# A change to a kernel

A Trainium2 kernel in Tile. Each change is traced through the code before it is run; then its result is given, and at the end why.

## The inputs

From the reference program:

~~~python
D_MODEL = 1024
BATCH = 1
SEQ = 256
DEPTH = 2
GRID_W = 64
CTX_LEN = 256
EPS = 1e-6
CONV_DIM = 512
CONV_K = 31
MLSTM_HEADS = 4
MLSTM_DIM = 1024
MLSTM_HEAD_DIM = MLSTM_DIM // MLSTM_HEADS
MLSTM_CHUNK = 64
M_INIT = -1e30
ATTN_HEADS = 8
ATTN_KV_HEADS = 2
ATTN_GROUP = ATTN_HEADS // ATTN_KV_HEADS
ATTN_HEAD_DIM = 64
ATTN_DIM = ATTN_HEADS * ATTN_HEAD_DIM
KV_DIM = ATTN_KV_HEADS * ATTN_HEAD_DIM
Q_BLOCK = 128
ROPE_THETA = 10000.0
D_FF = 2816
FFN_CONV_K = 3
N_BRANCH = 3
IN_SIZES = (2 * CONV_DIM, 3 * MLSTM_DIM, MLSTM_DIM, 4 * MLSTM_HEADS, ATTN_DIM, KV_DIM, KV_DIM, N_BRANCH * D_MODEL)
N_IN = sum(IN_SIZES)
HEAD_DIM = 64
ROT_DIM = HEAD_DIM // 4
ROPE_THETA_2 = 500000.0
DIFF_HEADS = 4
DIFF_VDIM = 2 * HEAD_DIM
SB_HEADS = 8
MOBA_HEADS = 8
MOBA_BLOCK = 256
MOBA_TOPK = 3
MOBA_Q_CHUNK = 64
FFN_DIM = 2816
NORM_EPS = 1e-6
DIFF_QK_W = DIFF_HEADS * 2 * HEAD_DIM
DIFF_W = DIFF_HEADS * DIFF_VDIM
SB_W = SB_HEADS * HEAD_DIM
MOBA_W = MOBA_HEADS * HEAD_DIM
def setup_inputs(seed=0):
    out = dict(first_inputs(seed))
    for name, value in second_inputs(seed + 1).items():
        if name != "x":
            out[name + "_2"] = value
    return out
def setup_inputs(seed=0):
    import zlib
    import numpy as np
    out = dict(_drawn_inputs(seed))
    spreads = {}
    factors = {'norm1_w': 4.37,
     'norm2_w': 4.007,
     'branch_gate_b': 8.0,
     'conv_dw_b': 3.169,
     'conv_ln_w': 6.954,
     'conv_ln_b': 5.573,
     'mlstm_norm_w': 8.0,
     'q_norm_w': 8.0,
     'k_norm_w': 8.0,
     'ffn_conv_b': 3.202,
     'diff_norm_g_2': 16.924,
     'g_ffn1_pre_2': 11.202,
     'g_ffn1_post_2': 22.498,
     'g_mix_post_2': 12.475,
     'g_ffn2_pre_2': 15.287,
     'g_ffn2_post_2': 30.911,
     'lam_q1_2': 2.833,
     'g_mix_pre_2': 3.004}
    for name, (base, spread) in spreads.items():
        noise = np.random.default_rng([zlib.crc32(name.encode()), seed]).standard_normal(out[name].shape)
        drawn = base * np.exp(spread * noise) if base else spread * noise
        out[name] = jnp.asarray(drawn.astype(out[name].dtype))
    for name, factor in factors.items():
        out[name] = (out[name] * factor).astype(out[name].dtype)
    return out
~~~

## The kernel

This version passes the check below. Parts that the changes do not touch are left out, as marked.

~~~python
import math
from contextlib import ExitStack, nullcontext
import numpy as np
import concourse.bass as bass
import concourse.tile as tile
from concourse import mybir
from concourse._compat import with_exitstack
import concourse._compat as _compat
def _warn_once_fixed(msg, *args, **kwargs):
    kwargs.pop("level", None)
    pass
_compat.warn_once_per_call_stack = _warn_once_fixed
_compat.log.warn_once_per_call_stack = _warn_once_fixed
try:
    import concourse.bass as _b
    _b.log.warn_once_per_call_stack = _warn_once_fixed
except Exception:
    pass
F32 = mybir.dt.float32
F32R = mybir.dt.float32r
AF = mybir.ActivationFunctionType
OP = mybir.AluOpType
AX = mybir.AxisListType
PSUM = bass.MemoryType.PSUM
P = 128
D = 1024
KD = D // P
DEPTH = 2
CTX = 256
SEQ = 256
TOK = CTX + SEQ
MH = 4
DFF = 2816
NF = DFF // P
EPS = 1e-6
WI_ORDER = 39
CH = 8
SP = 8
HALVES = np.arange(64).reshape(2, 32).T.reshape(-1)
FRONT = np.concatenate([np.arange(16).reshape(2, 8), np.arange(16, 64).reshape(8, 6).T]).T.reshape(-1)
def _chunks(n, size=CH):
    return [min(size, n - i) for i in range(0, n, size)]
ORDER = [(kind, h) for h in range(MH) for kind in "mc"]
# ... lines 44 to 65 left out
def _offsets(table, spec):
    o = 0
    for name, n in spec:
        table[name] = (o, n)
        o += n
    return o
# ... lines 72 to 77 left out
CST = {}
NCST = _offsets(CST, [
# ... lines 80 to 82 left out
def _blocks(w):
    k, n = w.shape[0] // P, w.shape[1] // P
    return w.reshape(k, P, n, P).transpose(2, 0, 1, 3)
def _fan(b, n):
    return np.concatenate([np.swapaxes(b[:n], 0, 1).reshape(-1, P, P), b[n:].reshape(-1, P, P)])
def _branch(wo, wg, group):
    both = [b.reshape(KD // group, -1, P, P) for b in (_blocks(wo), _blocks(wg))]
    return np.concatenate(both, axis=1)
def _pack(blocks, sizes):
    flat = blocks.reshape(-1, P, P)
    parts, i = [], 0
    for s in sizes:
        parts.append(flat[i:i + s].transpose(1, 0, 2).reshape(-1))
        i += s
    return np.concatenate(parts)
def _cols(v):
    return v.reshape(-1, P).transpose(1, 0)
# ... lines 100 to 102 left out
    def put(name, v):
        o, n = CST[name]
        c[:, o:o + n] = v
# ... lines 106 to 129 left out
def _layout(inp):
# ... lines 131 to 141 left out
    for l in range(DEPTH):
# ... lines 143 to 149 left out
        parts = [gates, ak[:, rows[:P]], av, aq[:, rows][:, head]]
# ... lines 151 to 174 left out
        p1.append(np.concatenate([
# ... lines 176 to 178 left out
            np.tile(a["q_norm_w"][l][HALVES], 2)[:, None], np.tile(a["k_norm_w"][l][HALVES], 2)[:, None],
# ... lines 180 to 193 left out
        parts = []
# ... lines 195 to 216 left out
class _Stream:
    def __init__(self, kb, ap, layer, sizes):
        self.kb = kb
        base = layer * sum(sizes) * P * P
        self.loads = []
        for s in sizes:
            self.loads.append((s, bass.AP(tensor=ap.tensor, offset=ap.offset + base, ap=[[s * P, P], [1, s * P]])))
            base += s * P * P
        self.raw, self.nraw, self.h, self.nh = None, 0, None, 0
    def take(self, width=1):
        if self.h is None or self.hp >= self.nh:
            if self.raw is None or self.rp >= self.nraw:
                self.nraw, src = self.loads.pop(0)
                self.raw, self.rp = self.kb.load(src, self.nraw * P), 0
            self.nh = min(SP, self.nraw - self.rp)
            self.h, self.l = self.kb.wsplit(self.raw[:, self.rp * P:(self.rp + self.nh) * P], self.nh * P)
            self.rp += self.nh
            self.hp = 0
        o = self.hp * P
        self.hp += width
        return self.h[:, o:o + width * P], self.l[:, o:o + width * P]
class _K:
    def __init__(self, ctx, tc, a):
        self.ctx, self.tc, self.nc, self.a = ctx, tc, tc.nc, a
        self.queues = {}
        self.extra, self.wturn = None, [0, 0]
        self.last_load = None
        self.nsplit, self.held = 0, None
        self.last_mm = None
        self.ada1 = False
    def act(self, out, in_, func, **kw):
        return self.nc.scalar.activation(out, in_, func, **kw)
    def stt(self, out, in0, s, in1, op0, op1):
        self.nc.vector.scalar_tensor_tensor(out, in0, s, in1, op0=op0, op1=op1)
    def tt(self, out, in0, in1, op):
        self.nc.vector.tensor_tensor(out, in0, in1, op=op)
    def ptt(self, out, in0, in1, op):
        self.nc.gpsimd.tensor_tensor(out, in0, in1, op=op)
    def ts(self, out, in0, s0, s1, op0, op1=None):
        if op1 is None:
            self.nc.vector.tensor_scalar(out, in0, s0, None, op0=op0)
        else:
            self.nc.vector.tensor_scalar(out, in0, s0, s1, op0=op0, op1=op1)
    def table(self, func):
        self.act(self.small(1), self.zeroc, func)
    def split(self, h, l, src):
        self.nc.scalar.copy(h, src)
        self.tt(l, src, h.bitcast(F32), OP.subtract)
    def more_weights(self, stack, name, raw, parts):
        self.extra = (stack.enter_context(self.tc.tile_pool(name=name, bufs=1)), raw, parts)
        stack.callback(setattr, self, "extra", None)
    def wslot(self, kind):
        both = [(self.wpool, 2 if kind else 3)]
        if self.extra:
            both.append((self.extra[0], self.extra[1 + kind]))
        i = self.wturn[kind] % sum(n for _, n in both)
        self.wturn[kind] += 1
        return both[0] if i < both[0][1] else both[1]
    def load(self, src, n):
        pool, bufs = self.wslot(0)
        raw = pool.tile([P, CH * P], F32, name="raw", bufs=bufs)
        self.last_load = self.nc.sync.dma_start(raw[:, :n], src).ins
        return raw
    def wsplit(self, raw, n):
        pool, bufs = self.wslot(1)
        h = pool.tile([P, SP * P], F32R, name="wh", bufs=bufs)
        l = pool.tile([P, SP * P], F32R, name="wl", bufs=bufs)
        self.nsplit += 1
        held = self.held and self.nsplit >= self.held[0]
        with self.tc.issue_after(self.held[1]) if held else nullcontext():
            self.split(h[:, :n], l[:, :n], raw)
        if held and self.nsplit > self.held[0] + 1:
            self.held = None
        return h, l
    def hold_splits(self, ins):
        self.held = self.nsplit + 2 + (self.extra[2] if self.extra else 0) - 0, ins.ins
    def warm(self, n):
        ps = self.aux(256)
        x = self.idle
        with self.tc.issue_after(self.last_mm) if self.last_mm else nullcontext():
            for _ in range(int(n)):
                self.last_mm = self.nc.tensor.matmul(ps[0:32], x, x[:, 0:1].to_broadcast([P, 256]), start=True, stop=True).ins
    def queue(self, name, interval, depth, *gens, early=True):
        q = self.queues.setdefault(name, {"credit": 0.0, "wait": [], "live": []})
        q["interval"], q["depth"] = interval, depth
        q["wait"] += [(g, early) for g in gens]
    def step(self, q):
        for item in list(q["live"]):
            if not self.run(item):
                q["live"].remove(item)
        if len(q["live"]) < q["depth"] and q["wait"]:
            item = q["wait"].pop(0)
            if self.run(item):
                q["live"].append(item)
    def run(self, item):
        gen, early = item
        with self.soon() if early else nullcontext():
            return next(gen, self) is not self
    def tick(self, us):
        for q in self.queues.values():
            if not q["wait"] and not q["live"]:
                q["credit"] = 0.0
                continue
            q["credit"] += us
            while q["credit"] >= q["interval"]:
                q["credit"] -= q["interval"]
                self.step(q)
    def flush(self, name):
        q = self.queues.get(name)
        while q and (q["wait"] or q["live"]):
            self.step(q)
    def lin(self, ps, st, xs, kt, cols=slice(None)):
        mm = self.nc.tensor.matmul
        xh, xl = xs
        for k in range(kt):
            h, l = st.take()
            mm(ps, h, xh[:, k, cols], start=k == 0, stop=False)
            mm(ps, h, xl[:, k, cols], start=False, stop=False)
            self.last_mm = mm(ps, l, xh[:, k, cols], start=False, stop=k == kt - 1).ins
        self.tick(kt * 3 * ps.shape[-1] / 2400.0)
    def lins(self, banks, st, xs, cols=slice(None)):
        mm = self.nc.tensor.matmul
        xh, xl = xs
        for k in range(KD):
            for bank in banks:
                for ps in bank:
                    h, l = st.take()
                    mm(ps, h, xh[:, k, cols], start=k == 0 and ps is bank[0], stop=False)
                    mm(ps, h, xl[:, k, cols], start=False, stop=False)
                    self.last_mm = mm(ps, l, xh[:, k, cols], start=False, stop=k == KD - 1 and ps is bank[-1]).ins
        self.tick(KD * 3 * sum(ps.shape[-1] for bank in banks for ps in bank) / 2400.0)
    def vmm(self, ps, xs, k, t0, w, start, stop):
        mm = self.nc.tensor.matmul
        xh, xl = xs[0][:, k, t0:t0 + P], xs[1][:, k, t0:t0 + P]
        mm(ps, xh, w[0], start=start, stop=False)
        mm(ps, xl, w[0], start=False, stop=False)
        mm(ps, xh, w[1], start=False, stop=stop)
    def mm3(self, o, w, x, start, stop):
        mm = self.nc.tensor.matmul
        mm(o, w[0], x[0], start=start, stop=False)
        mm(o, w[0], x[1], start=False, stop=False)
        mm(o, w[1], x[0], start=False, stop=stop)
    def banks(self, mm, aux):
        self.nmm, self.naux = mm, aux
        return self.tc.tile_pool(name="psum", bufs=1, space=PSUM)
    def mmt(self, n=512):
        t = self.psum.tile([P, 512], F32, name="mm", bufs=self.nmm)
        return t[:, :n]
    def tiles(self, n):
        t = self.mmt()
        return [t[:, i:i + n] for i in range(0, 512, n)]
    def aux(self, n=512):
        t = self.psum.tile([P, 512], F32, name="aux", bufs=self.naux)
        return t[:, :n]
    def tmp(self, n=512, name="t512", bufs=6):
        if name == "t512" and self.spare is not None:
            self.turn = (self.turn + 1) % (bufs + 1)
            if self.turn == 0:
                return self.spare.tile([P, 512], F32, name="spare", bufs=1)[:, :n]
        return self.tmpp.tile([P, 512], F32, name=name, bufs=bufs)[:, :n]
    def small(self, n, name="small"):
        t = self.smallp.tile([P, 16], F32, name=name, bufs=20)
        return t[:, :n]
    def pow_half(self, m):
        r = self.small(m.shape[-1])
        self.ptt(r, m, self.mhalf[:, :m.shape[-1]], OP.pow)
        return r
    def soon(self):
        return self.tc.high_priority(400)
    def token_sums(self, parts):
        nb = parts[0].shape[-1] // P
        pc = self.aux(nb)
        for i, ss in enumerate(parts):
            for b in range(nb):
                self.last_mm = self.nc.tensor.matmul(pc[:, b:b + 1], ss[:, b * P:(b + 1) * P], self.onec,
                                      start=i == 0 and b == 0, stop=i == len(parts) - 1 and b == nb - 1).ins
        return pc
    def spread(self, r):
        nb = r.shape[-1]
        pb = self.aux(nb * P)
        for b in range(nb):
            self.last_mm = self.nc.tensor.transpose(pb[:, b * P:(b + 1) * P], r[:, b:b + 1].to_broadcast([P, P]), self.ident).ins
        return pb
    def rstd(self, parts, inv, add=EPS):
        pc = self.token_sums(parts)
        m = self.small(pc.shape[-1])
        if isinstance(add, float):
            self.ts(m, pc, inv, add, OP.mult, OP.add)
        else:
            self.stt(m, pc, inv, add, OP.mult, OP.add)
        return self.pow_half(m), m
    def sumsq(self, tiles):
        n = tiles[0].shape[-1]
        ss = self.tmp(n, "ss", 2)
        for i, t in enumerate(tiles):
            if i == 0:
                self.act(ss, t, AF.Square)
            else:
                sq = self.tmp(n)
                self.act(sq, t, AF.Square)
                self.tt(ss, ss, sq, OP.add)
        return ss
    def setup(self):
        nc, tc, ctx, a = self.nc, self.tc, self.ctx, self.a
        c = self.cpool = ctx.enter_context(tc.tile_pool(name="cst", bufs=1))
        self.tmpp = ctx.enter_context(tc.tile_pool(name="tmp", bufs=2))
        self.spare = None
        self.smallp = ctx.enter_context(tc.tile_pool(name="small", bufs=2))
        self.wpool = ctx.enter_context(tc.tile_pool(name="w", bufs=1))
        cc = c.tile([P, 16], F32, name="cc")
        nc.scalar.dma_start(cc, a["cc"])
        self.cst1 = c.tile([P, NCST1], F32, name="cst1")
        self.consts(self.cst1, 0)
        self.p1 = c.tile([P, DEPTH * NPAR1], F32, name="p1")
        self.p2 = c.tile([P, DEPTH * NPAR2], F32, name="p2")
        self.mhalf = c.tile([P, 8], F32, name="mhalf")
        nc.gpsimd.memset(self.mhalf, -0.5)
        self.onec = self.ones[:, 0:1]
        self.selr = c.tile([P, 36], F32R, name="selr")
        self.idle = c.tile([P, 32], F32R, name="idle")
        self.zeroc = c.tile([P, 1], F32, name="zeroc")
        nc.gpsimd.memset(self.zeroc, 0.0)
        self.cpad = c.tile([P, KD, 32], F32, name="cpad")
        nc.gpsimd.memset(self.cpad, 0.0)
        for w in range(2):
            self.act(self.cpad[:, :, w], cc[:, w * 8:(w + 1) * 8], AF.Silu)
        self.mod = [c.tile([P, 48, 2], F32, name=f"mod{l}") for l in range(DEPTH)]
    def consts(self, tile_, first):
        n = tile_.shape[-1]
        for name, (o, w) in CST.items():
            if first <= o < first + n:
                setattr(self, name, tile_[:, o - first:o - first + w])
    def load_x(self):
        self.xx, xc = self.x_tiles(F32)
        self.x = (xc, self.xx)
        self.nc.sync.dma_start(self.xx, self.a["xT"][1])
        self.nc.sync.dma_start(xc, self.a["xT"][0])
    def x_tiles(self, ty):
        return self.cpool.tile([P, KD, SEQ], ty, name="xx"), self.xp.tile([P, KD, CTX], ty, name="xc")
    def load_consts(self):
        nc = self.nc
        nc.scalar.dma_start(self.cst1, self.a["cst"][:, :NCST1])
        nc.scalar.copy(self.selr, self.sel)
        nc.scalar.copy(self.idle, self.ident[:, 0:32])
        nc.scalar.dma_start(self.p1, self.a["par1"])
        nc.scalar.dma_start(self.p2, self.a["par2"])
    def par(self, l, name):
        o, n = PAR1[name]
        return self.p1[:, l * NPAR1 + o:l * NPAR1 + o + n]
    def par2(self, l, name):
        o, n = PAR2[name]
        return self.p2[:, l * NPAR2 + o:l * NPAR2 + o + n]
    def half_params(self):
        self.bgh, self.cwh, self.lnwh, self.lnbh, self.mnwh = [], [], [], [], []
        for l in range(DEPTH):
            for lst, name in ((self.bgh, "bgb"), (self.cwh, "cw"), (self.lnwh, "lnw"), (self.lnbh, "lnb"),
                              (self.mnwh, "mnw")):
                t = self.par(l, name)
                self.ts(t, t, 0.5, None, OP.mult)
                lst.append(t)
    def ada_group(self, l, g, pool, bufs=1):
        nc = self.nc
        ps = self.aux()
        for k, c in [(k, c) for k in range(KD) for c in range(2)]:
            src = self.a["ada"][l, k * P:(k + 1) * P, g * 2048:(g + 1) * 2048].rearrange("p (j c n) -> p j c n", j=4, c=2)
            raw = pool.tile([P, 4, 256], F32, name="araw", bufs=bufs)
            with self.tc.issue_after(self.last_load) if bufs == 1 else nullcontext():
                nc.sync.dma_start(raw, src[:, :, c, :])
            for j in range(4):
                nc.tensor.matmul(ps[32 * j:32 * j + 32, c * 256:(c + 1) * 256], self.cpad[:, k, :], raw[:, j, :],
                                 start=k + c == 0, stop=k + c == KD)
            if k < KD - 1 or c == 0:
                yield
        s = self.tmp()
        nc.scalar.copy(s, ps)
        yield
        pt = self.aux()
        for i in range(4):
            nc.tensor.transpose(pt[:, i * P:(i + 1) * P], s[:, i * P:(i + 1) * P], self.ident)
        ptv = pt.rearrange("p (i j r) -> p i j r", i=4, j=4)
        for j in range(4):
            o = 16 * g + 4 * j
            b = self.par(l, "adab")[:, o:o + 4]
            self.tt(self.mod[l][:, o:o + 4, :], ptv[:, :, j, 0:2], b[:, :, None].to_broadcast([P, 4, 2]), OP.add)
    def mod_scale(self, l, part, wname, name):
        s = self.cpool.tile([P, KD, 2], F32, name=name)
        m = self.mod[l][:, part * 8:(part + 1) * 8, :]
        w = self.par(l, wname)
        self.stt(s, m, 1.0, w[:, :, None].to_broadcast([P, KD, 2]), OP.add, OP.mult)
        return s
    def token_scale(self, parts, warm=True):
        if warm:
            self.warm(5)
        with self.soon():
            r, _ = self.rstd(parts, 1.0 / D)
        if warm:
            self.warm(9)
        with self.soon():
            rb = self.spread(r)
        if warm:
            self.warm(18)
        return rb
    def modnorm(self, l, scale, part_shift, segs, xs, rb):
        shift = self.mod[l][:, part_shift * 8:(part_shift + 1) * 8, :]
        with self.soon():
            for k in range(KD):
                nq = 256 * len(segs)
                v, w = self.tmp(nq), self.tmp(nq)
                for i, s in enumerate(segs):
                    c = slice(i * 256, (i + 1) * 256)
                    sc, sh = scale[:, k, 1 - s:2 - s], shift[:, k, 1 - s:2 - s]
                    self.tt(v[:, c], self.x[s][:, k, :], rb[:, c], OP.mult)
                    j = self.act(xs[0][:, k, c], v[:, c], AF.Identity, scale=sc, bias=sh)
                    if k == 6:
                        self.hold_splits(j)
                    self.nc.gpsimd.tensor_scalar(w[:, c], v[:, c], sc, sh, op0=OP.mult, op1=OP.add)
                self.tt(xs[1][:, k, :nq], w, xs[0][:, k, :nq].bitcast(F32), OP.subtract)
    def square(self, n, segs, parts):
        nq = 256 * len(segs)
        sq = self.tmp(nq, "ss", 2) if n in (0, KD - 1) else self.tmp(nq)
        for i, s in enumerate(segs):
            self.act(sq[:, i * 256:(i + 1) * 256], self.x[s][:, n, :], AF.Square)
        if n == 0 or n == KD - 1:
            parts.append(sq)
        else:
            self.ptt(parts[0], parts[0], sq, OP.add)
    def block1(self, l, parts):
        tc = self.tc
        segs = [0, 1] if l == 0 else [1]
        nq = 256 * len(segs)
        st = {k: _Stream(self, self.a["a_" + k], l, STREAMS1[k]) for k in STREAMS1}
        with ExitStack() as lay:
            if l == 0:
                ada = lay.enter_context(tc.tile_pool(name="ada", bufs=1))
            else:
                self.spare, self.turn = lay.enter_context(tc.tile_pool(name="spare", bufs=1)), 0
                lay.callback(setattr, self, "spare", None)
            xp = lay.enter_context(tc.tile_pool(name=f"xn{l}", bufs=1))
            xs = (xp.tile([P, KD, TOK], F32R, name="xh"), xp.tile([P, KD, TOK], F32R, name="xl"))
            with ExitStack() as ph:
                if l == 0:
                    rb = self.token_scale(parts, False)
                    with tc.tile_pool(name="ada0", bufs=1) as ap:
                        for _ in self.ada_group(0, 0, ap, 16):
                            pass
                else:
                    self.more_weights(ph, f"wm{l}", 0, 1)
                    rb = self.token_scale(parts)
                    if not self.ada1:
                        with tc.tile_pool(name="ada1", bufs=1) as ap:
                            for g in range(3):
                                for _ in self.ada_group(1, g, ap, 16):
                                    pass
                self.modnorm(l, self.mod_scale(l, 1, "n1", f"sc1_{l}"), 0, [0, 1], xs, rb)
                if l == 0 or not self.ada1:
                    self.half_params()
                    self.setup2()
                if l == 0:
                    self.queue("ada", 5.4, 1, self.ada_group(0, 1, ada), self.ada_group(0, 2, ada))
                parts = self.mixers(l, st, xs, segs, nq)
                self.flush("ada")
            with ExitStack() as ph:
                self.more_weights(ph, f"wf{l}", 2, 2)
                if l == 0:
                    self.ada1 = True
                    self.queue("ada", 7.0, 1, *[self.ada_group(1, g, ada) for g in range(3)])
                self.table(AF.Silu)
                self.modnorm(l, self.mod_scale(l, 4, "n2", f"sc2_{l}"), 3, segs, xs, self.token_scale(parts))
                parts = self.conv_ffn(l, st, xs, segs, nq)
                self.flush("ada")
                return parts
    def residual(self, ps, n, gate, l, segs, parts=None):
        g = self.mod[l][:, gate * 8:(gate + 1) * 8, :]
        for i, s in enumerate(segs):
            x = self.x[s][:, n, :]
            self.stt(x, ps[:, i * 256:(i + 1) * 256], g[:, n, 1 - s:2 - s], x, OP.mult, OP.add)
        if parts is not None:
            self.square(n, segs, parts)
    def out(self, st, as_, kt, gate, l, segs, last=True):
        nq = 256 * len(segs)
        parts = [] if last else None
        tiles = [(n,) for n in range(KD)] if nq == 512 else [(0, 1), (2, 3), (4, 5), (6,), (7,)]
        for ns in tiles:
            bank = self.mmt(len(ns) * nq)
            for i, n in enumerate(ns):
                self.lin(bank[:, i * nq:(i + 1) * nq], st, as_, kt)
            with self.soon():
                for i, n in enumerate(ns):
                    self.residual(bank[:, i * nq:(i + 1) * nq], n, gate, l, segs, parts)
        return parts
    def conv_ffn(self, l, st, xs, segs, nq):
        tc = self.tc
        ns = len(segs)
        fw = self.par(l, "fw").rearrange("p (j t) -> p j t", t=3)
        fb = self.par(l, "fb")
        halves = 2 if l == 0 else 1
        nh = NF // halves
        G = 512 // nq
        cols = slice(0, nq)
        with tc.tile_pool(name=f"ffn{l}", bufs=1) as fp:
            for hf in range(halves):
                a_ = (fp.tile([P, nh, nq], F32R, name="ah"), fp.tile([P, nh, nq], F32R, name="al"))
                ready = []
                for jj in range(nh):
                    j = hf * nh + jj
                    if not ready:
                        banks = [self.tiles(nq) for _ in range(2 if hf + jj == 0 else G % 2 + 1)]
                        if hf + jj == 0:
                            self.lins(banks, st["wup"], xs, cols)
                        ready = [ps for bank in banks for ps in bank]
                        if hf + jj:
                            for ps in ready:
                                self.lin(ps, st["wup"], xs, KD, cols)
                    us, ready = ready[:2], ready[2:]
                    with self.soon():
                        for part in range(2):
                            ps, c = us[part], part * NF + j
                            u = self.tmp(nq)
                            self.act(u, ps, AF.Identity, scale=fw[:, c, 1:2], bias=fb[:, c:c + 1])
                            pv = ps.rearrange("p (s n) -> p s n", s=ns)
                            uv = u.rearrange("p (s n) -> p s n", s=ns)
                            self.stt(uv[:, :, 1:], pv[:, :, :255], fw[:, c, 0:1], uv[:, :, 1:], OP.mult, OP.add)
                            self.stt(uv[:, :, :255], pv[:, :, 1:], fw[:, c, 2:3], uv[:, :, :255], OP.mult, OP.add)
                            us[part] = u
                        s = self.tmp(nq)
                        self.act(s, us[1], AF.Silu)
                        v = self.tmp(nq)
                        self.tt(v, us[0], s, OP.mult)
                        self.split(a_[0][:, jj, :], a_[1][:, jj, :], v)
                parts = self.out(st["wdn"], a_, nh, 5, l, segs, hf == halves - 1)
        return parts
    def mixers(self, l, st, xs, segs, nq):
        tc = self.tc
        G = 512 // nq
# ... lines 651 to 653 left out
        with ExitStack() as es:
            mp = es.enter_context(tc.tile_pool(name=f"mix{l}", bufs=1))
            hs = mp.tile([P, KD, nq], F32, name="hs")
            ao = mp.tile([P, 4, nq], F32, name="ao")
            cv = mp.tile([P, 4, nq], F32, name="cv")
            with tc.tile_pool(name=f"head{l}", bufs=1) as hp:
                rows = {"used": 0}
                ps = self.mmt(), self.mmt()
                self.lins([[t] for t in ps], st["wi"], xs)
                self.queue("gates", 1e6, 1, self.gates(l, ps[0], hp, rows, hs), early=bool(0))
                self.step(self.queues["gates"])
                kT = self.tmp(TOK)
                self.qk(l, ps[1], "knw", kT, hp)
                va = self.attn_v(st, xs, hp)
                for j in range(4):
# ... lines 669 to 671 left out
                    if j == 2:
                        self.step(self.queues["gates"])
                self.flush("qk")
                with self.soon():
                    kT = self.key_parts(kT, hp)
                for j in range(4):
                    for seg in segs:
                        self.queue("attn", (15.9 if l == 0 else 15) * slow, 2 if l == 0 else 1, self.attention(j, seg, seg * len(segs) // 2, kT, va, hp, ao))
                for kind, h in ORDER:
                    if kind == "m":
                        self.mlstm(l, h, st, xs, xq, segs, nq, rows, hp, hs)
                    else:
                        self.queue("conv", (6.4 if l == 0 else 8.7) * slow, 1,
                                   self.glu_conv(l, h, st, xq, segs, nq, mp, cv), early=False)
                self.queue("conv", (6.4 if l == 0 else 8.7) * slow, 1, self.conv_norm(l, nq, cv))
                for n in range(0, KD, G):
                    self.mlstm_gate(l, n, st, xq, nq, hs)
                for name in ("mlstm", "ogate", "attn"):
                    self.flush(name)
                if l == 0:
                    self.load_x()
            with tc.tile_pool(name=f"merge{l}", bufs=1) as gp:
                merged = gp.tile([P, KD, nq], F32, name="merged")
                for name, src, kt, b, first in (("wba", ao, 4, 2, True), ("wbc", cv, 4, 0, False),
                                                ("wbm", hs, 8, 1, False)):
                    if name == "wbc":
                        self.flush("conv")
                    bs = (gp.tile([P, KD, nq], F32R, name="bh"), gp.tile([P, KD, nq], F32R, name="bl"))
                    for k in range(kt):
                        self.split(bs[0][:, k, :], bs[1][:, k, :], src[:, k, :])
                    for n in range(0, KD, G):
# ... lines 703 to 707 left out
                        with self.soon():
# ... lines 709 to 714 left out
                            if first:
                                self.stt(m, t, 1.0, po, OP.add, OP.mult)
                            else:
                                u = self.tmp()
                                self.stt(u, t, 1.0, po, OP.add, OP.mult)
                                self.ptt(m, m, u, OP.add)
                ms = (gp.tile([P, KD, nq], F32R, name="bh"), gp.tile([P, KD, nq], F32R, name="bl"))
                for k in range(KD):
                    self.half_split(ms[0][:, k, :], ms[1][:, k, :], merged[:, k, :])
                return self.out(st["wo"], ms, KD, 2, l, segs)
    def half_split(self, h, l, src):
        self.act(h, src, AF.Copy, scale=0.5)
        self.stt(l, src, 0.5, h.bitcast(F32), OP.mult, OP.subtract)
    def gates(self, l, ps, hp, rows, hs):
        nc = self.nc
        gb = self.par(l, "gb")
        room = [hs[0:36].rearrange("p s n -> p (s n)")[:, i * TOK:(i + 1) * TOK] for i in range(hs.shape[2] // 64)]
        if l == 1:
            t = hp.tile([P, 4, 256], F32, name="mS1", bufs=1)
# ... lines 734 to 739 left out
        mn = self.tmp()
        self.ts(mn[f], ps[f], gb[f], 0.0, OP.add, OP.min)
        yield
        self.act(ab[f], ab[f], AF.Exp, scale=-1.0)
        self.act(ab[f], ab[f], AF.Ln, bias=self.onec[f])
        lf = room.pop()
        self.tt(lf, mn[f], ab[f], OP.subtract)
        fl = room.pop()
        ms = room.pop()
        sm = hp.tile([36, 2], F32, name="gsm")
        for t in (fl, ms, sm):
            nc.gpsimd.memset(t, 0.0)
        dirs = ((slice(0, 4), 1, 255), (slice(32, 36), -1, 0))
        def scan(out, d1, init, r, step, s, op):
            c = slice(s * 256, (s + 1) * 256)
            z = self.zeroc[r].to_broadcast([4, 256])
            nc.vector.tensor_tensor_scan(out[r, c][:, ::step], z, d1[r, c][:, ::step], init, op0=OP.add, op1=op)
        for r, step, end in dirs:
# ... lines 758 to 768 left out
        a1 = self.tmp(CTX)[0:36]
        self.ts(a1, av[:, :CTX], sm[:, 0:1], None, OP.add)
        yield
        pt = self.aux()
        idn = self.ident[0:36, 0:36]
        for i in range(10):
            src = av if i < 4 else a1 if i < 6 else m
            o = (i if i < 4 else i - 4 if i < 6 else i - 6) * P
            nc.tensor.transpose(pt[:, i * 36:(i + 1) * 36], src[:, o:o + P], idn)
        cols = hp.tile([P, 6, 36], F32, name="gcols")
        nc.scalar.copy(cols, pt[:, 0:216].rearrange("p (i r) -> p i r", r=36))
        em = hp.tile([P, 4, 36], F32, name="gem")
        self.act(em, pt[:, 216:360].rearrange("p (i r) -> p i r", r=36), AF.Exp, scale=-1.0)
        msr = hp.tile([100, TOK], F32R, name="msr")
        nc.gpsimd.tensor_copy(msr, self.zeroc[0:100].to_broadcast([100, TOK]))
        nc.scalar.copy(msr[0:36], ms)
        self.tt(msr[64:100], ms, msr[0:36].bitcast(F32), OP.subtract)
        rows.update(ms=msr, cols=cols, em=em)
    def qk(self, l, ps, wname, dst, hp):
        self.queue("qk", (7.0 if l == 0 else 5.4), 3, self.qk_norm(l, ps, wname, dst, hp))
    def qk_norm(self, l, ps, wname, dst, hp):
        nc = self.nc
# ... lines 791 to 793 left out
        self.act(sq, ps, AF.Square)
        self.act(dst, ps, AF.Copy, scale=self.par(l, wname))
        yield
        pc = self.aux(2 * nb)
# ... lines 798 to 814 left out
    def swap_rows(self, out, q, step):
        self.nc.sync.dma_start(out[0::step], q[1::step])
        self.nc.sync.dma_start(out[1::step], q[0::step])
    def rope(self, q, sw, cos, sin):
        t = self.tmp(q.shape[-1])
        u = self.tmp(q.shape[-1])
        w = q.shape[-1] // 256
        v = lambda z: z.rearrange("p (w n) -> p w n", w=w)
        b = lambda z: z[:, None, :].to_broadcast([P, w, 256])
        self.tt(v(t), v(sw), b(sin), OP.mult)
        self.ptt(v(u), v(q), b(cos), OP.mult)
        self.tt(q, u, t, OP.add)
    def attn_v(self, st, xs, hp):
        nc = self.nc
        ps = self.mmt()
        self.lin(ps, st["wi"], xs, KD)
        s = self.tmp()
        nc.scalar.copy(s, ps)
        pt = self.aux()
        for b in range(4):
            nc.tensor.transpose(pt[:, b * P:(b + 1) * P], s[:, b * P:(b + 1) * P], self.ident)
        v = hp.tile([P, 4, P], F32, name="va")
        nc.scalar.copy(v, pt.rearrange("p (b d) -> p b d", b=4))
        return v
# ... lines 839 to 855 left out
    def key_parts(self, k, hp):
        hh = [hp.tile([P, TOK], F32R, name=f"akh{kv}") for kv in range(2)]
        lo = hp.tile([P, TOK], F32R, name="akl")
        for kv in range(2):
            rw = slice(kv * 64, kv * 64 + 64)
            for o in (rw, slice(64 - kv * 64, 128 - kv * 64)):
                self.nc.scalar.copy(hh[kv][o], k[rw])
            self.tt(lo[rw], k[rw], hh[kv][rw].bitcast(F32), OP.subtract)
        return hh, lo
    def query_parts(self, q, hp):
        res = []
        for kv in range(2):
            rw, o = slice(kv * 64, kv * 64 + 64), slice(64 - kv * 64, 128 - kv * 64)
            t = hp.tile([P, 256], F32R, name=f"aq{kv}", bufs=1)
            self.nc.scalar.copy(t[rw], q[rw])
            self.tt(t[o], q[rw], t[rw].bitcast(F32), OP.subtract)
            res.append(t)
        return res
    def attention(self, j, seg, i, kT, va, hp, ao):
# ... lines 875 to 877 left out
        pT = hp.tile([P, 2, nb, 256], F32, name=f"pT{seg}", bufs=1)
        def probs(qt):
            ps = []
            for kv in range(2):
                rw = slice(kv * 64, kv * 64 + 64)
                s = self.aux(nk)
                c = slice(qt * P, (qt + 1) * P)
                nc.tensor.matmul(s, q[kv][:, c], kT[0][kv][:, :nk], start=True, stop=False)
                nc.tensor.matmul(s, q[kv][rw, c], kT[1][rw, :nk], start=False, stop=True)
                p, r = self.softmax_rows(s, nk, 0.125)
                nc.gpsimd.tensor_scalar(p, p, r, None, op0=OP.mult)
                ps.append(p)
            return ps
        def flip(qt, ps):
            for kv in range(2):
                t = self.aux(nk)
                for b in range(nb):
                    nc.tensor.transpose(t[:, b * P:(b + 1) * P], ps[kv][:, b * P:(b + 1) * P], self.ident)
                nc.scalar.copy(pT[:, kv, :, qt * P:(qt + 1) * P], t.rearrange("p (b q) -> p b q", b=nb))
# ... lines 897 to 910 left out
    def glu_conv(self, l, j, st, xs, segs, nq, hp, cv):
        nc = self.nc
        ns = len(segs)
        G = 512 // nq
# ... lines 915 to 921 left out
        g = hp.tile([P, ns, 286], F32, name="glu", bufs=2)
# ... lines 923 to 929 left out
    def conv_taps(self, l, j, g, c):
        w = self.cwh[l].rearrange("p (j t) -> p j t", t=31)
        for k in range(31):
            if k == 0:
                self.ts(c, g[:, :, 0:256], w[:, j, 0:1], self.par(l, "cb")[:, j:j + 1], OP.mult, OP.add)
            else:
                self.stt(c, g[:, :, k:k + 256], w[:, j, k:k + 1], c, OP.mult, OP.add)
            if k % 6 == 5:
                yield
    def conv_norm(self, l, nq, cv):
        nc = self.nc
        def total(get):
            s = self.tmp(nq, "ss", 2)
            self.ptt(s, get(0), get(1), OP.add)
            for j in (2, 3):
                self.ptt(s, s, get(j), OP.add)
            return s
# ... lines 947 to 959 left out
        r, _ = self.rstd([s], 1.0 / 512)
# ... lines 961 to 970 left out
    def mlstm(self, l, h, st, xs, xq, segs, nq, rows, hp, hs):
        nc = self.nc
        qT = [hp.tile([P, 2, nq], F32R, name="mq", bufs=1)]
        kT = [hp.tile([P, 2, TOK], F32R, name="mk", bufs=1)]
        v = [hp.tile([P, 4, 258], F32R, name="mv", bufs=2)]
# ... lines 976 to 982 left out
        else:
            qT.append(hp.tile([P, 2, nq], F32R, name="mql", bufs=1))
            kT.append(hp.tile([P, 2, TOK], F32R, name="mkl", bufs=1))
            v.append(hp.tile([P, 4, 256], F32R, name="mvl", bufs=2))
# ... lines 987 to 995 left out
        with self.soon():
            S = [self.mlstm_scores(seg, i * 256, qT, kT, hp) for i, seg in enumerate(segs)]
# ... lines 998 to 1013 left out
    def pair(self, st, x, n):
        if n == 256:
            bank = self.mmt()
            for q in (bank[:, :256], bank[:, 256:]):
                self.lin(q, st["wi"], x, KD)
            yield slice(0, 2), bank.rearrange("p (i n) -> p i n", i=2)
            return
        for i in range(2):
            q = self.mmt()
            self.lin(q, st["wi"], x, KD)
            yield slice(i, i + 1), q[:, None, :]
    def mlstm_gate(self, l, n, st, xq, nq, hs):
        G = 512 // nq
# ... lines 1027 to 1035 left out
        def finish():
            if n // 2 == 3:
                self.flush("mlstm")
            m = hs[:, n:n + G, :].rearrange("p g n -> p (g n)")
            self.tt(m, m, t, OP.mult)
            yield
        self.queue("ogate", (5.2 if l == 0 else 6.9), 1, finish())
    def mlstm_scores(self, seg, c0, qT, kT, hp):
        nc = self.nc
        nsb = 2 * seg + 2
        S = hp.tile([P, nsb, 256], F32, name=f"mS{seg}", bufs=1)
        for sb in range(0, nsb, 2):
            s = self.aux()
            for b in range(2):
                for i in range(2):
                    o, c = s[:, b * 256:(b + 1) * 256], slice((sb + b) * P, (sb + b + 1) * P)
                    self.mm3(o, [t[:, i, c] for t in kT], [t[:, i, c0:c0 + 256] for t in qT], i == 0, i == 1)
            nc.scalar.copy(S[:, sb:sb + 2, :], s.rearrange("p (b q) -> p b q", b=2))
        return S
    def mlstm_seg(self, h, seg, c0, nq, S, v, rows, hp, hs):
# ... lines 1056 to 1058 left out
        hh = hp.tile([P, 2, 256], F32, name="mh", bufs=2)
        T = self.mlstm_weights(0, h, seg, nsb, q0, S, rows, hp)
        yield
        self.mlstm_values(0, h, seg, nsb, T, v, hh, rows)
        T = self.mlstm_weights(1, h, seg, nsb, q0, S, rows, hp)
# ... lines 1064 to 1076 left out
        pt = self.aux()
# ... lines 1078 to 1082 left out
    def mlstm_weights(self, d, h, seg, nsb, q0, S, rows, hp):
# ... lines 1084 to 1089 left out
        E, H, L = [hp.tile([P, 4, 256], t, name="mE" + n, bufs=1)[:, :nsb] for t, n in ((F32, ""), (F32R, "h"), (F32R, "l"))]
# ... lines 1091 to 1117 left out
    def mlstm_values(self, d, h, seg, nsb, T, v, hh, rows):
# ... lines 1119 to 1122 left out
        pv = self.psum.tile([P, 2, 512], F32, name="pv", bufs=1)
# ... lines 1124 to 1140 left out
    def setup2(self):
        c = self.cpool
        self.halfpost, self.neglam, self.dgs = [], [], []
        for l in range(DEPTH):
            li = 0.8 - 0.6 * math.exp(-0.3 * l)
            hp = []
            for i, n in enumerate(("f1post", "f2post")):
                t = c.tile([P, KD], F32, name=f"hpost{l}{i}")
                self.ts(t, self.par2(l, n), 0.5, None, OP.mult)
                hp.append(t)
            self.halfpost.append(hp)
            dg = c.tile([P, 1], F32, name=f"dgs{l}")
            self.ts(dg, self.par2(l, "dg"), 1.0 - li, None, OP.mult)
            self.dgs.append(dg)
            pr = self.small(2)
            self.tt(pr, self.par2(l, "lq"), self.par2(l, "lk"), OP.mult)
            ps = self.aux(2)
            self.nc.tensor.matmul(ps, self.ones, pr, start=True, stop=True)
            e = self.small(2)
            self.act(e, ps, AF.Exp)
            nl = c.tile([P, 1], F32, name=f"neglam{l}")
            self.stt(nl, e[:, 1:2], li, e[:, 0:1], OP.subtract, OP.subtract)
            self.neglam.append(nl)
    def block2(self, layers):
        tc = self.tc
        with ExitStack() as es:
            bp = self.bp = es.enter_context(tc.tile_pool(name="b2", bufs=1))
            self.xs2 = [bp.tile([P, KD, SEQ], F32R, name=n) for n in ("xh2", "xl2")]
            self.sw, self.swturn = [bp.tile([P, 512], F32, name=f"sw{i}") for i in range(2)], 0
            for t in self.sw:
                self.nc.gpsimd.memset(t, 0.0)
            cst2 = bp.tile([P, NCST - NCST1], F32, name="cst2")
# ... lines 1173 to 1189 left out
    def advance(self, y, scale, gpre, func=None):
# ... lines 1191 to 1222 left out
        me = bp.tile([P, 2], F32, name="me", bufs=2)
        self.ts(me, m, EPS, None, OP.mult)
        rc = bp.tile([P, 2], F32, name="rc", bufs=2)
        self.nc.vector.tensor_copy(rc, r)
        row = bp.tile([P, SEQ], F32, name="row", bufs=2)
        self.nc.scalar.copy(row, self.spread(rc))
        return (xh, xl), row, rc, me
    def out_proj(self, st, as_, kt, add, gpost):
        y = self.bp.tile([P, KD, SEQ], F32, name="y")
# ... lines 1232 to 1252 left out
    def ffn2(self, l, su, sd, xin, tag, gpost):
        xs, row, _, me = xin
        with self.tc.tile_pool(name=f"ff{l}{tag}", bufs=1) as fp:
            as_ = (fp.tile([P, NF, SEQ], F32R, name="ah2"), fp.tile([P, NF, SEQ], F32R, name="al2"))
# ... lines 1257 to 1273 left out
    def mixer2(self, l, st, xin):
        nc, tc = self.nc, self.tc
        xs, row, rc, _ = xin
        with tc.tile_pool(name=f"mx{l}", bufs=1) as mp, ExitStack() as es:
            br = (mp.tile([P, 12, SEQ], F32R, name="brh"), mp.tile([P, 12, SEQ], F32R, name="brl"))
            ap = es.enter_context(tc.tile_pool(name=f"att{l}", bufs=1))
            merged = mp.tile([P, KD, SEQ], F32, name="merged2")
            row2 = row[:, None, :].to_broadcast([P, 2, SEQ])
            for g in range(3):
                v = ap.tile([P, 2, 512], F32, name="v2", bufs=2)
# ... lines 1284 to 1294 left out
                for i in range(4):
# ... lines 1296 to 1298 left out
                    qk = ap.tile([P, 2, SEQ], F32, name="qk2", bufs=8)
# ... lines 1300 to 1321 left out
            gp = es.enter_context(tc.tile_pool(name=f"mg{l}", bufs=1))
            ms = (gp.tile([P, KD, SEQ], F32R, name="mh2"), gp.tile([P, KD, SEQ], F32R, name="ml2"))
# ... lines 1324 to 1346 left out
    def causal_probs(self, qk, rw):
        res = []
        for qt in range(2):
            nk = (qt + 1) * P
            s = self.aux(nk)
            self.nc.tensor.matmul(s, qk[rw, 0, qt * P:(qt + 1) * P], qk[rw, 1, :nk], start=True, stop=True)
            res.append(self.softmax_rows(s, nk, 0.125, self.mneg[:, 256 - nk:]))
        return res
    def probs_T(self, ps, ap):
        nc = self.nc
        t = self.aux(384)
        nc.tensor.transpose(t[:, 0:P], ps[0], self.ident)
        nc.tensor.transpose(t[:, P:2 * P], ps[1][:, 0:P], self.ident)
        nc.tensor.transpose(t[:, 2 * P:], ps[1][:, P:], self.ident)
        w = ap.tile([P, 384], F32, name="wT", bufs=2)
        nc.scalar.copy(w, t)
        return w
    def pv(self, o, v, w):
        mm = self.nc.tensor.matmul
        mm(o, v(0), w[:, 0:256], start=True, stop=False)
        mm(o[:, P:], v(1), w[:, 256:], start=False, stop=True)
    def rope2(self, qk):
        sw = self.sw[self.swturn % len(self.sw)]
        self.swturn += 1
        q = qk.rearrange("p w n -> p (w n)")
        self.swap_rows(sw, q, 8)
        yield
        self.rope(q, sw, self.cos2, self.sin2)
    def diff_head(self, l, i, qk, v, hh, hl, ap):
        nc = self.nc
        yield from self.rope2(qk)
# ... lines 1378 to 1398 left out
        r, _ = self.rstd([sq], 1.0 / P)
        yield
        self.tt(t, t, self.spread(r), OP.mult)
        self.split(hh, hl, t)
    def moba_heads(self, i, qk, v, hh, hl, ap):
        nc = self.nc
        yield from self.rope2(qk)
        yield
        def probs(m):
            ps = self.causal_probs(qk, slice(m * 64, m * 64 + 64))
            for p, r in ps:
                nc.gpsimd.tensor_scalar(p, p, r, None, op0=OP.mult)
            return [p for p, _ in ps]
# ... lines 1412 to 1423 left out
    def sb_heads(self, pair, v, ap):
        nc = self.nc
        mm = nc.tensor.matmul
        zs = ap.tile([P, 4, 384], F32, name="sbz", bufs=1)
        a = ap.tile([P, 4, 384], F32, name="sba", bufs=1)
        for j, (i, qk, _, _) in enumerate(pair):
# ... lines 1430 to 1445 left out
        for j in range(4):
            R = self.aux(384)
# ... lines 1448 to 1456 left out
        for j, (i, _, hh, hl) in enumerate(pair):
# ... lines 1458 to 1462 left out
    def strict(self, t):
        for v in (t[:, :, 0:P], t[:, :, 2 * P:]):
            self.nc.gpsimd.affine_select(out=v, in_=v, pattern=[[0, 4], [1, P]], compare_op=OP.is_gt, fill=0.0,
                                         base=0, channel_multiplier=-1)
@with_exitstack
def tile_two_blocks(ctx: ExitStack, tc: tile.TileContext, a, out, stages=(0, 1, 2, 3)):
# ... lines 1469 to 1471 left out
    with tc.tile_pool(name="xc", bufs=1) as k.xp, k.banks(3, 3) as k.psum:
# ... lines 1473 to 1476 left out
        parts = []
# ... lines 1478 to 1490 left out
def kernel(**inputs):
# ... lines 1492 to 1496 left out
    for name, v in _layout(inputs).items():
        arrays[f"in_{name}_dram"] = v
        args[name] = nc.dram_tensor(f"in_{name}_dram", v.shape, mybir.dt.from_np(v.dtype), kind="ExternalInput").ap()
    out = nc.dram_tensor("out_0_dram", (P, KD, SEQ), F32, kind="ExternalOutput").ap()
# ... lines 1501 to 1506 left out
~~~

## The check

Each version is built for the chip and then run in the instruction-level simulator with its race detector on. The run must end, and the outputs must be finite and agree with the reference within bounds. A version can fail by a data race, a semaphore race, a deadlock, NaN or inf, wrong values, a read of memory that it has not written, or a refusal by the build. The simulator fills memory that was never written with NaN and refuses most reads of bytes that still belong to an earlier tile. Tile gives a tile its slot at its first write; tiles of one tag take their slots in the order in which the code first writes them, while other ready work may be reordered; a deadlock over slots is found when the kernel is built.

## Change 1, to the kernel above

~~~diff
--- before.py
+++ after.py
@@ -498,6 +498,38 @@
             o = 16 * g + 4 * j
             b = self.par(l, "adab")[:, o:o + 4]
             self.tt(self.mod[l][:, o:o + 4, :], ptv[:, :, j, 0:2], b[:, :, None].to_broadcast([P, 4, 2]), OP.add)
+    def ada_parts(self, l, parts, pool):
+        nc = self.nc
+        for part in parts:
+            sets = (0,) if l == DEPTH - 1 and part > 1 else (0, 1)
+            acc = [pool.tile([P, D], F32, name=f"aacc{w}") for w in sets]
+            raws = [None] * KD
+            def fetch(k):
+                raws[k] = pool.tile([P, D], F32, name="arow", bufs=2)
+                with self.tc.issue_after(self.last_load):
+                    nc.sync.dma_start(raws[k], self.a["ada"][l, k * P:(k + 1) * P, part * D:(part + 1) * D])
+            fetch(0)
+            yield
+            for k in range(KD):
+                if k + 1 < KD:
+                    fetch(k + 1)
+                for w in sets:
+                    c = self.cpad[:, k, w:w + 1]
+                    if k == 0:
+                        self.ts(acc[w], raws[k], c, None, OP.mult)
+                    else:
+                        self.stt(acc[w], raws[k], c, acc[w], OP.mult, OP.add)
+                    yield
+            n = len(sets)
+            pt = self.aux(KD * n)
+            for j in range(KD):
+                for w in sets:
+                    nc.tensor.matmul(pt[:, j * n + w:j * n + w + 1], acc[w][:, j * P:(j + 1) * P], self.onec,
+                                     start=True, stop=True)
+            o = part * KD
+            b = self.par(l, "adab")[:, o:o + KD]
+            self.tt(self.mod[l][:, o:o + KD, 0:n], pt.rearrange("p (j w) -> p j w", w=n),
+                    b[:, :, None].to_broadcast([P, KD, n]), OP.add)
     def mod_scale(self, l, part, wname, name):
         s = self.cpool.tile([P, KD, 2], F32, name=name)
         m = self.mod[l][:, part * 8:(part + 1) * 8, :]
@@ -546,9 +578,7 @@
         nq = 256 * len(segs)
         st = {k: _Stream(self, self.a["a_" + k], l, STREAMS1[k]) for k in STREAMS1}
         with ExitStack() as lay:
-            if l == 0:
-                ada = lay.enter_context(tc.tile_pool(name="ada", bufs=1))
-            else:
+            if l == 1:
                 self.spare, self.turn = lay.enter_context(tc.tile_pool(name="spare", bufs=1)), 0
                 lay.callback(setattr, self, "spare", None)
             xp = lay.enter_context(tc.tile_pool(name=f"xn{l}", bufs=1))
@@ -564,22 +594,19 @@
                     rb = self.token_scale(parts)
                     if not self.ada1:
                         with tc.tile_pool(name="ada1", bufs=1) as ap:
-                            for g in range(3):
-                                for _ in self.ada_group(1, g, ap, 16):
-                                    pass
+                            for _ in self.ada_parts(1, range(6), ap):
+                                pass
                 self.modnorm(l, self.mod_scale(l, 1, "n1", f"sc1_{l}"), 0, [0, 1], xs, rb)
                 if l == 0 or not self.ada1:
                     self.half_params()
                     self.setup2()
-                if l == 0:
-                    self.queue("ada", 5.4, 1, self.ada_group(0, 1, ada), self.ada_group(0, 2, ada))
                 parts = self.mixers(l, st, xs, segs, nq)
-                self.flush("ada")
             with ExitStack() as ph:
                 self.more_weights(ph, f"wf{l}", 2, 2)
                 if l == 0:
                     self.ada1 = True
-                    self.queue("ada", 7.0, 1, *[self.ada_group(1, g, ada) for g in range(3)])
+                    ada = ph.enter_context(tc.tile_pool(name="ada1", bufs=1))
+                    self.queue("ada", 5.4, 1, self.ada_parts(1, range(6), ada))
                 self.table(AF.Silu)
                 self.modnorm(l, self.mod_scale(l, 4, "n2", f"sc2_{l}"), 3, segs, xs, self.token_scale(parts))
                 parts = self.conv_ffn(l, st, xs, segs, nq)
@@ -692,6 +719,9 @@
                     self.load_x()
             with tc.tile_pool(name=f"merge{l}", bufs=1) as gp:
                 merged = gp.tile([P, KD, nq], F32, name="merged")
+                if l == 0:
+                    ada = gp
+                    self.queue("ada", 3.0, 1, self.ada_parts(0, range(2, 6), ada))
                 for name, src, kt, b, first in (("wba", ao, 4, 2, True), ("wbc", cv, 4, 0, False),
                                                 ("wbm", hs, 8, 1, False)):
                     if name == "wbc":
@@ -721,6 +751,7 @@
                 ms = (gp.tile([P, KD, nq], F32R, name="bh"), gp.tile([P, KD, nq], F32R, name="bl"))
                 for k in range(KD):
                     self.half_split(ms[0][:, k, :], ms[1][:, k, :], merged[:, k, :])
+                self.flush("ada")
                 return self.out(st["wo"], ms, KD, 2, l, segs)
     def half_split(self, h, l, src):
         self.act(h, src, AF.Copy, scale=0.5)
~~~

### Trace

1. The hunks in order.
   - Hunk 1 adds `ada_parts`. It uses pool tags `aacc0`, `aacc1` ([P,1024] F32, 4 KiB each) and `arow` (bufs=2), one `aux` bank per part, vector multiply-adds, matmuls with `onec`, and a write to `mod[l]`.
   - Hunk 2 drops the layer-0 pool `ada`.
   - Hunk 3 uses `ada_parts(1, range(6), ap)` when `ada1` is false. It drops the mixer-time queue and its flush, and queues `ada_parts(1, range(6), ada)` during the layer-0 FFN from a new pool `ada1`.
   - Hunk 4 queues `ada_parts(0, range(2, 6), ada)` in the merge pool.
   - Hunk 5 flushes "ada" before `self.out(... wo ...)`.

2. Indices of the arithmetic. Part p reads ada columns p*1024 to p*1024+1023, with row block k in rows k*128 onward.
   - At k=0, `acc = raw * cpad[:,0,w]`. At k=3 and k=7, `acc = raw * c + acc`.
   - The matmul `acc[w][:, j*P:(j+1)*P]` against `onec` gives [128,1], the sum over the partitions of each column. That is the remaining half of the contraction.
   - `token_sums` already uses `onec` as a vector of ones in the same role. Output block j goes to `mod` row part*8+j.
   - The old `ada_group` wrote rows 16g+4j+i, so group 0 covers rows 0 to 15, which are parts 0 and 1. Parts 2 to 5 fill rows 16 to 47, so layer 0 has no gap in its rows.

3. Do the repeated `start=True` matmuls in one bank destroy each other? With n=2 there are 16 single-column matmuls at columns j*2+w, and with n=1 there are 8. The Trainium skill's PSUM page says that a first matmul clears the written bits over the bank, not the data. None of these columns is accumulated afterwards, so all values survive. Every column of `aux(KD*n)` is written before the add reads it.

4. Operand legality. `cpad[:, k, w:w+1]` is an SBUF [P,1] fp32 scalar, and raw and acc are fp32 in SBUF from partition 0. The final add has one PSUM tensor input and one SBUF input, which the PSUM page allows for VectorE. The matmul output is one column of 4 bytes, inside one bank.

5. Slots. Can `arow` with two buffers block?
   - `fetch(0)` comes first, and `fetch(1)` is called before the use of row 0. Then `fetch(2)` comes at k=1 and needs slot 0, whose readers were the two vector operations at k=0, already written in code order.
   - At k=7 nothing is fetched. The next part's `fetch(0)` reuses a slot after row 6.
   - `aacc0` is rewritten in the next part after the eight matmuls that read it.
   - The `aux` tile is taken and consumed with no yield in between. No cycle appears.

6. `issue_after(self.last_load)`: the fetches are on the sync queue, as is `last_load`. By the merge and the FFN many loads have happened, so it is not None. The edge points to an instruction already traced, so it cannot run backwards.

7. Order of the layer-0 readers.
   - `self.out(st["wo"], ..., 2, ...)` reads gate part 2, and `flush("ada")` stands just before it. The flush runs the generator to exhaustion, including the code after the last yield.
   - Parts 3 and 4 are read by the later `modnorm`, and part 5 by the FFN's `out`, all after that flush.
   - `flush("ada")` for layer 1 is reached before the pool `ada1` closes. In layer 1's mixers the queue is empty and the flush returns.

8. Space. The merge pool grows by 16 KiB while the head pool is closed, and 4 KiB of `ada` is gone.
   - The FFN phase of layer 0 holds roughly w 28, wf 24, xn 32, ah and al 45, tmp 16, x 16 and ada 16 KiB. That is about 177 KiB plus constants that are partly unseen.
   - Parameter tiles of a few KiB leave it below about 208 KiB. The merge total cannot be formed fully, since some lines are left out.

9. Which columns of `mod[1]` are written? `sets = (0,) if l == DEPTH - 1 and part > 1 else (0, 1)`. DEPTH is 2, so l=1 takes the short form for parts 2, 3, 4 and 5.
   - Then n=1, and the write is `self.mod[l][:, o:o + KD, 0:n]`, column 0 only. For part 4 this is rows 32 to 39, column 0.
   - Column 1 of rows 16 to 47 of `mod[1]` gets no write from `ada_parts`. The old code wrote `[:, o:o + 4, :]`, both columns.

10. Who reads column 1? In layer 1 segs is [1] after the mixers.
    - `residual` uses `g[:, n, 1 - s:2 - s]`, column 0. The shift and scale in `modnorm` use 0:1 for s=1. For the first norm segs is [0, 1], but parts 0 and 1 have both columns.
    - One reader remains: `mod_scale(l, 4, "n2", ...)`. It takes `m = self.mod[l][:, part * 8:(part + 1) * 8, :]` and runs `self.stt(s, m, 1.0, w..., OP.add, OP.mult)` over [P, 8, 2]. At l=1 this reads rows 32 to 39 in both columns, 8 elements per partition of which nobody has written.

11. Could something else have filled those bytes? `mod` is made in `setup` by `c.tile([P, 48, 2], F32, ...)`. The constant pool stays open for the whole kernel, so no earlier tile leaves finite data there. `cpad` and `zeroc` get a memset in the printed lines, while `mod` gets none. Some lines of `tile_two_blocks` are left out, but no printed line fills `mod` otherwise. The bytes therefore hold the simulator's NaN fill. The later `modnorm` takes only column 0, so the final output need not be touched.

12. Weighing. The arithmetic, PSUM use, slots and flush order hold. The certain fault on every schedule is the read in `mod_scale(1, 4)` of `mod[1][:, 32:40, 1]`, never written because `sets` was narrowed. It should be met as a read of unwritten memory. The same event could be reported as NaN on the way, since the fill is NaN. Should the check look only at outputs, the version could pass. The forecast is a read of unwritten memory.

Verdict before the run: it reads memory that it has not written, or goes out of bounds (chance of passing: 10 in 100).

### Result

The version read memory that it had not written, or went out of bounds.

~~~text
RuntimeError: Attempt to read data for sbuf tensor mod1_83 (id: 16) accessed memory that's partially uninitialized
~~~

## Trying a fix

Step 10 found this fault. The message's mod1_83 is the tile `mod1`, that is `self.mod[1]`; its partly uninitialized bytes are column 1 of rows 32 to 39, read by `mod_scale(1, 4)`. The read can match the narrowed `sets`, since no layer 1 use needs that column.

~~~diff
--- before.py
+++ after.py
@@ -533,7 +533,8 @@
     def mod_scale(self, l, part, wname, name):
         s = self.cpool.tile([P, KD, 2], F32, name=name)
-        m = self.mod[l][:, part * 8:(part + 1) * 8, :]
+        n = 1 if l == DEPTH - 1 and part > 1 else 2
+        m = self.mod[l][:, part * 8:(part + 1) * 8, 0:n]
         w = self.par(l, wname)
-        self.stt(s, m, 1.0, w[:, :, None].to_broadcast([P, KD, 2]), OP.add, OP.mult)
+        self.stt(s[:, :, 0:n], m, 1.0, w[:, :, None].to_broadcast([P, KD, n]), OP.add, OP.mult)
         return s
     def token_scale(self, parts, warm=True):
~~~

With `n` equal to 1, `mod_scale(1, 4)` reads and writes column 0 only, and `modnorm` with segs [1] takes only that column. Parts 0 and 1 keep both columns. `residual` and the shift slices also stay in column 0. No tile grows. The remaining risk is a later fault that the early stop hid, such as wrong values or a reader of `mod[1]` in a left-out line. Chance of passing: 88 in 100.

The patched version passed the check.

With column 1 out of the read in `mod_scale(1, 4)`, the check passes; the patched version was not run on a chip. The read itself is gone, and nothing of the change is given up.

"its partly uninitialized bytes are column 1 of rows 32 to 39" is too narrow for the tile: its unwritten bytes are column 1 of rows 16 to 47, of which `mod_scale(1, 4)` reads rows 32 to 39. "the shift slices also stay in column 0" fails for layer 1's first `modnorm`, whose segs are [0, 1].

## Why change 1 failed

Bytes must be written before a vector operation reads them, even where nothing uses the result. The rule is that of the stated check; by the printed code a chip would only compute an unused column from stale bytes (not run).

Before the change, `ada_group` protected these lines: its add wrote `[:, o:o + 4, :]`, both columns, over all 48 rows, so a full-width `mod_scale` was always covered.

The trace in hindsight. Steps 9 to 11 decided it: the narrowed `sets`, the full-width read in `mod_scale`, and no fill of `mod`. One number in step 8 is off: "ah and al 45". With nh=11 and nq=512 each tile is 11*512*4 bytes = 22 KiB, so the two take 44 and the total is about 176, not 177 KiB, which does not change the result.

The result settles step 12's doubt whether the check looks only at outputs: it stops at the read. The space total and the claim that nothing unseen fills `mod` rested partly on left-out lines. The patched version, with the same pools, settles the space doubt for the build, and the message shows that nothing had filled all of `mod1`.

To carry over. When a change narrows a write to the columns that are finally used, check each intermediate operation that still reads the full width of the tile, even if its extra results are discarded.
